# A change to a kernel

A Trainium2 kernel in raw Bass. Each change is traced through the code before it is run; then its result is given, and at the end why.

## The inputs

From the reference program:

~~~python
D_MODEL = 1024
BATCH = 1
SEQ = 128
DEPTH = 2
DEC_BATCH = 1
DEC_SEQ = 512
PAST_LEN = 128
GRID_W = 64
N_EVEN = (DEPTH + 1) // 2
N_ODD = DEPTH // 2
ADA_CHUNKS = 6
EPS = 1e-6
HY_WIDTH = D_MODEL // 2
HY_ORDER = 2
HY_BANDS = 16
HY_EMB = 1 + 2 * HY_BANDS
HY_FFN = 64
S5_WIDTH = D_MODEL // 2
S5_CH = 16
S5_GROUPS = S5_WIDTH // S5_CH
S5_P = 64
ML_WIDTH = D_MODEL
ML_HEADS = 8
ML_DH = ML_WIDTH // ML_HEADS
ML_CHUNK = 128
PK_HEADS = 8
PK_DQ = 256
PK_HALF = PK_DQ // 2
N_KEYS = 128
N_EXPERTS = N_KEYS * N_KEYS
PK_TOPK = 16
PEER_BLOCK = 128
kernel_name = 'hyena_s5_mlstm_peer_diffusion_step'
~~~

The reference program's inputs, by name, type and shape:

~~~text
x_prompt: float32 [1, 128, 1024]
x_sample: float32 [1, 512, 1024]
state_s5_re: float32 [1, 1, 2, 32, 64]
state_s5_im: float32 [1, 1, 2, 32, 64]
state_mlstm_C: float32 [1, 1, 2, 8, 128, 128]
state_mlstm_n: float32 [1, 1, 2, 8, 128]
state_mlstm_m: float32 [1, 1, 2, 8]
c: float32 [1, 1024]
c_ctx: float32 [1024]
norm_g: float32 [2, 2, 1024]
ada_w: float32 [2, 1024, 6144]
ada_b: float32 [2, 6144]
final_g: float32 [1024]
ev_w_in: float32 [1, 1024, 2048]
hy_conv_w: float32 [1, 3, 1536]
hy_conv_b: float32 [1, 1536]
hy_w1: float32 [1, 33, 64]
hy_b1: float32 [1, 64]
hy_w2: float32 [1, 64, 64]
hy_b2: float32 [1, 64]
hy_w3: float32 [1, 64, 2048]
hy_freq: float32 [1, 64]
hy_decay: float32 [1, 2048]
hy_bias: float32 [1, 2, 512]
s5_a_re: float32 [1, 2, 32, 64]
s5_a_im: float32 [1, 2, 32, 64]
s5_b_re: float32 [1, 2, 32, 64, 16]
s5_b_im: float32 [1, 2, 32, 64, 16]
s5_c_re: float32 [1, 2, 32, 16, 64]
s5_c_im: float32 [1, 2, 32, 16, 64]
s5_log_step: float32 [1, 2, 32]
s5_d: float32 [1, 512]
s5_glu_w: float32 [1, 512, 512]
s5_glu_b: float32 [1, 512]
ev_w_out: float32 [1, 1024, 1024]
od_w_in: float32 [1, 1024, 4128]
od_gate_b: float32 [1, 4, 8]
ml_conv_w: float32 [1, 3, 2048]
ml_conv_b: float32 [1, 2048]
ml_norm_g: float32 [1, 1024]
od_w_out: float32 [1, 1024, 1024]
pk_w_q: float32 [2, 1024, 2048]
pk_keys: float32 [2, 8, 2, 128, 128]
pk_u: float32 [2, 16384, 1024]
pk_v: float32 [2, 16384, 1024]
~~~

## The kernel

This version passes the check below. Parts that the changes do not touch are left out, as marked.

~~~python
import math
from contextlib import ExitStack, contextmanager
import numpy as np
import concourse.bass as bass
from concourse import mybir
F32 = mybir.dt.float32
U32 = mybir.dt.uint32
I32 = mybir.dt.int32
ALU = mybir.AluOpType
ACT = mybir.ActivationFunctionType
AX = mybir.AxisListType
P = 128
D = 1024
# ... lines 14 to 30 left out
class Line:
    def __init__(self, eng, sem):
        self.eng, self.sem, self.n, self.at = eng, sem, 0, 0
    def then(self, ins, mark=None):
        self.count(ins)
        self.settle(mark)
    def count(self, ins):
        self.n += 1
        ins.then_inc(self.sem, 1)
        return self.n
    def settle(self, mark=None, upto=None):
        if mark is None:
            self.eng.wait_ge(self.sem, self.at + (upto or self.n))
        else:
            wait_apart(self.eng, self.sem, self.at + self.n, mark)
    @contextmanager
    def loop(self, start, stop, per):
        before, was = self.n, self.at
        assert isinstance(was, int)
        with self.eng.Fori(start, stop) as i:
            self.at, self.n = was + before + (i - start) * per, 0
            yield i
# ... lines 53 to 59 left out
def stage(nc, *names):
    sems = [nc.alloc_semaphore(numbered(n)) for n in names]
    with ExitStack() as ctx:
        yield ctx, sems
# ... lines 64 to 66 left out
def carried(nc, *names):
    sems = [nc.alloc_semaphore(numbered(n)) for n in names]
    yield sems
# ... lines 70 to 80 left out
HEADS = 8
TOPK = 16
SLOTS = HEADS * TOPK
CODES = 2 * HEADS
# ... lines 85 to 93 left out
OWN_STEPS = SLOTS // WAYS
# ... lines 95 to 115 left out
PAIRS_KEPT = 65
UNIT_STEPS = (OWN_STEPS, SLOTS, SLOTS)
UNIT_AT = (0, OWN_STEPS, OWN_STEPS + SLOTS)
UNIT_SLOTS = OWN_STEPS + 2 * SLOTS
# ... lines 120 to 129 left out
    return maker(g) == "A"
def before(g):
    return sum(maker(k) == maker(g) for k in range(g))
def dots_by(k):
    return min(P, max(AHEAD + EXTRA + min(k + 1, AHEAD), AHEAD + k + 1))
PLACE_U, PLACE_V = [CODES + c for c in range(AHEAD + EXTRA)], []
for k in range(P):
    PLACE_V.append(CODES + len(PLACE_U) + len(PLACE_V))
    if dots_by(k) > len(PLACE_U):
        PLACE_U.append(CODES + len(PLACE_U) + len(PLACE_V))
def block_of_dots(c):
    return PLACE_U[c]
def block_of_sums(c):
    return PLACE_V[c]
def dots_with(k):
    return range(dots_by(k - 1) if k else AHEAD + EXTRA, dots_by(k))
SIDE_STEPS = 5
def passes_by(c):
    return c + 1 + dots_by(c) - AHEAD - EXTRA
def rows_by(c):
    return min(ROWS, ROWS_BEFORE + (ROWS - ROWS_BEFORE) * passes_by(c) // passes_by(ROWS_DONE))
def chunk_of_row(n):
    return next(c for c in range(P) if rows_by(c) > n)
FOLD_AT = chunk_of_row(last_row(("v", 0))) + 2
def experts(nc, T, ps, X, mod, gates, ident, layer, shared, HT, H, blk, first_blocks, out):
    names = [f"row_in{b}" for b in range(RING)]
    blocks = [f"block_in{b}" for b in range(BLOCKS)]
    with stage(nc, "next_in", "x_final", "squared", "ms_ready", "rooted", "h_ready",
               "turned", "next_out", "sum_done", "y_ready", "y_out", "block_used", "q_out", "scored", "score_used", "exp_in", "exp_out",
               "dve_line", "iota_done", "distances", "hot_by_act", "hot_by_dve", "cols_set", "cols_turned", "cols_out", "hot_first",
               "hot_second", "spread", "spread_out", "gates_put0", "gates_put1", "gates_got0",
               "gates_got1", "dots_out", "weighed", "idx_ready", "row_used", "own_dots", "own_gelu", "own_sum", "fold_done", "fold_out",
               "g_free", "g_in", *names, *blocks) as (
            ctx, (next_in, x_final, squared, ms_ready, rooted, h_ready, turned, next_out,
                  sum_done, y_ready, y_out, block_used,
                  q_out, scored, score_used, exp_in, exp_out, dve_line, iota_done, distances, hot_by_act, hot_by_dve, cols_set,
                  cols_turned, cols_out, hot_first, hot_second, spread, spread_out, gates_put0,
                  gates_put1, gates_got0, gates_got1, dots_out, weighed, idx_ready, row_used,
                  own_dots, own_gelu, own_sum, fold_done, fold_out, g_free, g_in, *rings)):
        row_in, block_in = rings[:RING], rings[RING:]
        gates_put, gates_got = (gates_put0, gates_put1), (gates_got0, gates_got1)
        cand = buf(ctx, nc, "sums", [P, HEADS, 2 * P])
        rest = buf(ctx, nc, "rest", [P, NT * P])
        top = buf(ctx, nc, "top_value", [P, NT, CODES, TOPK])
        where = buf(ctx, nc, "top_index", [P, NT, CODES, TOPK], U32)
        best_of = buf(ctx, nc, "best_value", [P, ND, HEADS, TOPK])
        at_of = buf(ctx, nc, "best_at", [P, ND, HEADS, TOPK], U32)
        picked = buf(ctx, nc, "picked", [P, NT, 3, SLOTS])
        cols = buf(ctx, nc, "picked_T", [P, ND, 3, P])
        iota17 = buf(ctx, nc, "iota17", [P, TOPK + 1])
        iota128 = buf(ctx, nc, "iota128", [P, P])
        e_sum = buf(ctx, nc, "exp_sum", [P, HEADS])
        idx = buf(ctx, nc, "expert", [P, UNIT_SLOTS], U32)
        dots = buf(ctx, nc, "own_dots", [P, UNIT_SLOTS])
        act_w = buf(ctx, nc, "expert_weight", [P, UNIT_SLOTS])
        own_gate = buf(ctx, nc, "own_gate", [P, OWN_STEPS])
        fold = buf(ctx, nc, "fold", [P, OWN])
        rows = buf(ctx, nc, "expert_rows", [P, RING, D])
        acc = buf(ctx, nc, "acc", [P, 2, D])
        dense_act = buf(ctx, nc, "dense_act", [P, AHEAD, DENSE])
        ms = buf(ctx, nc, "mean_square", [P, NT])
        root = buf(ctx, nc, "root", [P, NT])
        block = ctx.enter_context(nc.Block())
        wt = cols[:, :, :, :].rearrange("p z a t -> p (z a t)")[:, 0:WEIGHED * DENSE].rearrange(
            "p (b t) -> p b t", t=DENSE)
        at_part = act_w[:, UNIT_AT[1]:UNIT_SLOTS].rearrange("p (a s) -> p a s", a=2).bitcast(U32)
        shifted = rest[:, 2 * P:4 * P].rearrange("p (a s) -> p a s", a=2).bitcast(U32)
        folded = picked[:, 0:ND].rearrange("p z a s -> p (z a s)")[:, 0:D]
        keys = shared[:, 0:2 * D].rearrange("p (c n) -> p c n", c=CODES)
        HTR = shared[:, 2 * D:4 * D].rearrange("p (k t) -> p k t", k=KD)
        first_hot, second_hot = (rows[:, 4 * b:4 * b + 4, :].rearrange(
            "p b (t n) -> p (b t) n", n=P) for b in range(2))
        staged = [shared[:, b * 2 * D:(b + 1) * 2 * D].rearrange("p (g t j) -> p g t j", t=BATCH,
                                                                j=KEYS_A_GROUP) for b in range(2)]
        gate_in = [shared[:, b * 3 * D:b * 3 * D + DENSE * KEYS_A_GROUP] for b in range(2)]
        gate_of = [g.rearrange("p (t j) -> p t j", j=KEYS_A_GROUP) for g in gate_in]
        g_row = cand[:, :, :].rearrange("p (g h) n -> p g (h n)", g=2)
        gain, scale, shift = rows[:, 5, :], rows[:, 6:8, :], rows[:, 8:10, :]
        junk = rows[:, 0, :]
        HTN = shared[:, 0:KD * TOK].rearrange("p (k t) -> p k t", k=KD)
# ... lines 210 to 217 stand in the diff
        def scores(c):
            return ps[:, (4 + 2 * (c % 2)) * HALF:(4 + 2 * (c % 2)) * HALF + NT * P].rearrange(
                "p (t n) -> p t n", t=NT)
        def hot(hots, n, count=1):
            at_ = n % HOTS
            return hots[:, at_, :] if count == 1 else hots[:, at_:at_ + count, :]
        def activation_of(c):
            if AHEAD <= c < AHEAD + EXTRA:
                return more_act[:, c - AHEAD, :]
            return dense_act[:, (c if c < AHEAD else c - EXTRA) % AHEAD, :]
        def e_of(i):
            return picked[:, i, 2, :].rearrange("p (h k) -> p h k", h=HEADS)
        def part_of(first, size, q):
            return (first // size + q) % (P // size) * size
        def dense_dots(c):
            bank = c % 2 if c < EARLY[ND] else 6 + c % 2
            return ps[:, bank * HALF:bank * HALF + DENSE]
        fold_bank = (6 + dots_with(FOLD_AT)[0] % 2) * HALF
        @block.sync
        def _(sp):
            def load(n, src):
                b = n % BLOCKS
                if n >= BLOCKS:
                    sp.wait_ge(block_used, n - BLOCKS + 1)
                    sp.dma_start(blk[:, b, :], src).then_inc(block_in[b], 16)
            for c in range(CODES):
                load(c, W[c])
            for c in range(AHEAD + EXTRA):
                load(block_of_dots(c), U[c])
            for c in range(P):
                if c == 1:
                    for b in range(2):
                        sp.wait_ge(gates_put[b], 16 * batches // 2)
                    for b in range(2):
                        sp.dma_start(gate_in[b], gates[b].rearrange("i t j -> i (t j)")
                                     ).then_inc(gates_got[b], 16)
                elif c > KEYS_A_GROUP and c % KEYS_A_GROUP == BLOCKS // 2 and c + KEYS_A_GROUP < P:
                    g = c // KEYS_A_GROUP + 1
                    sp.wait_ge(weighed, KEYS_A_GROUP * (g - 1))
                    sp.dma_start(gate_in[g % 2], gates[g].rearrange("i t j -> i (t j)")
                                 ).then_inc(gates_got[g % 2], 16)
                if c == 5 * KEYS_A_GROUP:
                    sp.wait_ge(g_free, 1)
                    for g in range(2):
                        sp.dma_start(g_row[:, g, :], mod_row(mod, layer, g, 5)).then_inc(g_in, 16)
                load(block_of_sums(c), V[c * P:(c + 1) * P, :])
                for n in dots_with(c):
                    load(block_of_dots(n), U[n])
            sp.wait_ge(row_used, ROWS)
            g_next = T["norm_g"][1, 0] if layer == 0 else T["final_g"]
            sp.dma_start(gain, g_next.partition_broadcast(P)).then_inc(next_in, 16)
            for g in range(2 - 2 * layer):
                for dst, n in ((scale, 1), (shift, 0)):
                    sp.dma_start(dst[:, g, :], mod_row(mod, 1, g, n)).then_inc(next_in, 16)
            if layer == 1:
                for j, t in enumerate(LAST):
                    sp.wait_ge(y_ready, j + 1)
                    sp.dma_start(out[t * P:(t + 1) * P, :], X[:, t, :]).then_inc(y_out, 16)
                sp.wait_ge(y_out, 16 * NT)
        @block.gpsimd
        def _(pool):
            pool.iota(iota17[:], pattern=[[1, TOPK + 1]], base=0, channel_multiplier=0,
                      allow_small_or_imprecise_dtypes=True).then_inc(iota_done, 1)
            pool.iota(iota128[:], pattern=[[1, P]], base=0, channel_multiplier=0,
                      allow_small_or_imprecise_dtypes=True).then_inc(iota_done, 1)
            pool.wait_ge(iota_done, 2)
            for z in range(ND):
                pool.wait_ge(cols_out, z + 1)
                for t in range(min(P, DENSE - z * P)):
                    n = z * P + t
                    if maker(n // 4) != "P":
                        continue
                    if n % 4 == 0 and n >= HOTS:
                        pool.wait_ge(spread, n + 4 - HOTS)
                    pool.tensor_scalar(hot(first_hot, n), iota128[:],
                                       cols[:, z, 0, t:t + 1], None, ALU.is_equal
                                       ).then_inc(hot_first, 1)
            pool.wait_ge(spread, DENSE)
            for phase in PHASES:
                kind, u = phase
# ... lines 298 to 308 left out
        def _(act):
# ... lines 310 to 401 left out
            def square(j):
# ... lines 403 to 407 left out
                act.activation(junk, X[:, LAST[j], :], ACT.Square,
# ... lines 409 to 437 left out
        def _(pe):
# ... lines 439 to 472 left out
            def columns(z):
# ... lines 474 to 476 left out
                for a in range(3):
                    at_ = (4 + z % 2) * HALF + a * P
                    mm = pe.transpose(ps[:, at_:at_ + P], picked[:, z, a, :], ident[:])
# ... lines 480 to 564 left out
            if layer == 0:
                pe.wait_ge(dots_out, P)
                for j in range(NT):
                    next_turn(j)
        @block.vector
        def _(dve):
            line = Line(dve, dve_line)
            dve.wait_ge(iota_done, 2)
            def search(step, src, left, values, places):
                if step == 0:
                    return dve.max(values[:, 0:8], src)
                if step == 1:
                    dve.max_index(places[:, 0:8], values[:, 0:8], src)
                    return dve.match_replace(left, values[:, 0:8], src, LOWEST)
                if step == 2:
                    return dve.max(values[:, 8:16], left)
                return dve.max_index(places[:, 8:16], values[:, 8:16], left)
            def by_code(c):
                dve.wait_ge(scored, c + 1)
                for step in range(4):
                    for i in range(NT):
                        ins = search(step, scores(c)[:, i, :], rest[:, i * P:(i + 1) * P],
                                     top[:, i, c, :], where[:, i, c, :])
                    line.then(ins)
                dve.sem_inc(score_used, 1)
            wide = [P, HEADS, TOPK, TOPK]
            def pairs(i):
                return top[:, i].rearrange("p (h a) k -> p h a k", a=2)
            def by_head_dense(h):
                for at_, a, many, few in BLOCKS_OF_PAIRS:
                    shape = [P, ND, many, few]
                    line.count(dve.tensor_tensor(
                        cand[:, 0:ND, at_:at_ + many * few].rearrange("p z (a b) -> p z a b", a=many),
                        top[:, 0:ND, 2 * h, a:a + many].unsqueeze(3).to_broadcast(shape),
                        top[:, 0:ND, 2 * h + 1, 0:few].unsqueeze(2).to_broadcast(shape), ALU.add))
                for step in range(4):
                    line.settle()
                    for z in range(ND):
                        line.count(search(step, cand[:, z, 0:PAIRS_KEPT], cand[:, 4 + z, 0:PAIRS_KEPT],
                                          best_of[:, z, h, :], at_of[:, z, h, :]))
                line.settle()
            def by_head(i):
                best, at = best_of[:, 0], at_of[:, 0]
                pair = pairs(i)
                line.settle()
                left = rest[:, 0:HEADS * PAIRS_KEPT].rearrange("p (h n) -> p h n", h=HEADS)
                for at_, a, many, few in BLOCKS_OF_PAIRS:
                    shape = [P, HEADS, many, few]
                    line.count(dve.tensor_tensor(
                        cand[:, :, at_:at_ + many * few].rearrange("p h (a b) -> p h a b", a=many),
                        pair[:, :, 0, a:a + many].unsqueeze(3).to_broadcast(shape),
                        pair[:, :, 1, 0:few].unsqueeze(2).to_broadcast(shape), ALU.add))
                    yield
                for step in range(4):
                    line.settle()
                    for h in range(HEADS):
                        line.count(search(step, cand[:, h, 0:PAIRS_KEPT], left[:, h, :], best[:, h, :],
                                          at[:, h, :]))
                        yield
                yield from experts_of(i, best, at)
            def experts_of(i, best, at):
                pair = pairs(i)
                line.settle()
                dve.tensor_tensor(e_of(i), best, best[:, :, 0:1].to_broadcast([P, HEADS, TOPK]),
                                  ALU.subtract).then_inc(exp_in, 1)
                yield
                flat = at.rearrange("p h k -> p (h k)")
                in_block, block_of = shifted[:, 0, :], shifted[:, 1, :]
                dve.tensor_scalar(in_block, flat, TOPK - 1, TOPK, ALU.bitwise_and, ALU.bitwise_or)
                line.count(dve.tensor_scalar(block_of, flat, 4, None, ALU.logical_shift_right))
                yield
                line.settle()
                line.count(dve.tensor_tensor(in_block, in_block, block_of, ALU.logical_shift_left))
                yield
                line.settle()
                dve.tensor_scalar(at_part[:, 0, :], in_block, 4, None, ALU.logical_shift_right)
                line.count(dve.tensor_scalar(at_part[:, 1, :], in_block, TOPK - 1, None,
                                             ALU.bitwise_and))
                yield
                line.settle()
# ... lines 645 to 669 stand in the diff
                if i >= ND:
                    at_ = UNIT_AT[i - ND + 1]
                    dve.scalar_tensor_tensor(
                        out=idx[:, at_:at_ + SLOTS], in0=picked[:, i, 0, :], scalar=float(P),
                        in1=picked[:, i, 1, :], op0=ALU.mult, op1=ALU.add).then_inc(idx_ready, 1)
                    yield
                if i == ND - 1:
                    for q in range(WAYS):
                        some = slice(q * OWN_STEPS, (q + 1) * OWN_STEPS)
                        ins = dve.scalar_tensor_tensor(
                            out=idx[q * OWN:(q + 1) * OWN, 0:OWN_STEPS],
                            in0=picked[P - OWN:P, i, 0, some], scalar=float(P),
                            in1=picked[P - OWN:P, i, 1, some], op0=ALU.mult, op1=ALU.add)
                    ins.then_inc(idx_ready, 1)
                    yield
                dve.wait_ge(exp_out, i + 1)
                line.then(dve.tensor_reduce(e_sum[:], e_of(i), AX.X, ALU.add))
                yield
                line.then(dve.reciprocal(e_sum[:], e_sum[:]))
                yield
                line.then(dve.tensor_tensor(
                    e_of(i), e_of(i), e_sum[:, :].unsqueeze(2).to_broadcast([P, HEADS, TOPK]), ALU.mult))
                if i < ND:
                    dve.sem_inc(cols_set, 1)
                if i == ND - 1:
                    for q in range(WAYS):
                        ins = dve.tensor_copy(
                            own_gate[q * OWN:(q + 1) * OWN, :],
                            picked[P - OWN:P, i, 2, q * OWN_STEPS:(q + 1) * OWN_STEPS])
                    line.count(ins)
                yield
            def second_hots(z):
                dve.wait_ge(cols_out, z + 1)
                for t in range(min(P, DENSE - z * P)):
                    n = z * P + t
                    if n % 4 == 0 and n >= HOTS:
                        dve.wait_ge(spread, n + 4 - HOTS)
                    if n % 4 == 0 and maker(n // 4) == "D":
                        dve.tensor_tensor(hot(first_hot, n, 4),
                                          iota128[:, :].unsqueeze(1).to_broadcast([P, 4, P]),
                                          cols[:, z, 0, t:t + 4].unsqueeze(2).to_broadcast(
                                              [P, 4, P]), ALU.is_equal).then_inc(hot_by_dve, 1)
                    dve.tensor_scalar(hot(second_hot, n), iota128[:],
                                      cols[:, z, 1, t:t + 1], cols[:, z, 2, t:t + 1],
                                      ALU.is_equal, ALU.mult).then_inc(hot_second, 1)
            def weigh(c):
                g = c // KEYS_A_GROUP
                if c % KEYS_A_GROUP == 0:
                    dve.wait_ge(gates_got[g % 2], 16 * (g // 2 + 1))
                dve.wait_ge(dots_out, c + 1)
                if c >= WEIGHED:
                    dve.wait_ge(block_used, block_of_sums(c - WEIGHED) + 1)
                dve.tensor_tensor(wt[:, c % WEIGHED, :], activation_of(c),
                                  gate_of[g % 2][:, :, c % KEYS_A_GROUP], ALU.mult
                                  ).then_inc(weighed, 1)
            def add_to_x(t):
                line.then(dve.tensor_tensor(X[:, t, :], X[:, t, :], acc[:, 0, :], ALU.add))
                dve.sem_inc(x_final, 1)
            def own_u(u):
                first = first_row(("u", u))
                for n in range(UNIT_STEPS[u]):
                    r, at_ = first + n, UNIT_AT[u] + n
                    dve.wait_ge(row_in[r % RING], 16 * (r // RING + 1))
                    dve.tensor_tensor_reduce(rows[:, r % RING, :], rows[:, r % RING, :],
                                             H[:, (u - 1) % 3, :], 1.0, 0.0, ALU.mult, ALU.add,
                                             dots[:, at_:at_ + 1]).then_inc(row_used, 1)
                    if n < UNIT_STEPS[u] - 1:
                        yield
                dve.wait_ge(row_used, first + UNIT_STEPS[u])
                dve.sem_inc(own_dots, 1)
                yield
            def own_v(u):
                first = first_row(("v", u))
                own = slice(UNIT_AT[u], UNIT_AT[u] + UNIT_STEPS[u])
                dve.wait_ge(own_gelu, u + 1)
                line.then(dve.tensor_tensor(act_w[:, own], act_w[:, own],
                                            picked[:, ND + u - 1, 2, :] if u else own_gate[:],
                                            ALU.mult))
                for n in range(UNIT_STEPS[u]):
                    r = first + n
# ... lines 750 to 758 left out
                    if n < UNIT_STEPS[u] - 1:
                        yield
# ... lines 761 to 771 left out
                yield
            def add_split():
# ... lines 774 to 785 left out
                line.settle()
# ... lines 787 to 796 left out
            def normalize(j):
# ... lines 798 to 804 left out
                if layer == 1:
                    dve.scalar_tensor_tensor(out=X[:, t, :], in0=X[:, t, :],
# ... lines 807 to 812 left out
                line.then(dve.scalar_tensor_tensor(out=h, in0=X[:, t, :], scalar=root[:, j:j + 1],
# ... lines 814 to 850 left out
            line.settle()
# ... lines 852 to 858 left out
HYW = 512
# ... lines 860 to 872 left out
def start(nc, T, ps, X, ident, cond_s, mod, KC, KS, spare, spare_rows, H):
    blocks = MOD_FIRST // HALF
    with stage(nc, "cond_in", "first_in", "small_in", "decay_in", "ada_in0", "ada_in1", "x_in",
# ... lines 876 to 927 left out
        def _(sp):
# ... lines 929 to 932 left out
            sp.dma_start(X[:], T["x"]).then_inc(x_in, 16)
# ... lines 934 to 1055 left out
        def _(act):
# ... lines 1057 to 1074 left out
            def squares(t):
# ... lines 1076 to 1078 left out
                for n, v in enumerate((A, B)):
# ... lines 1080 to 1082 left out
                line.settle()
# ... lines 1084 to 1106 left out
            for t in range(NT):
# ... lines 1108 to 1110 left out
                act.activation(junk, X[:, t, :], ACT.Square,
# ... lines 1112 to 1131 left out
        def _(dve):
# ... lines 1133 to 1148 left out
            def taps(t):
# ... lines 1150 to 1161 left out
                line.count(dve.tensor_tensor(B[:, t], A[:, t], tmp[:], ALU.subtract))
                line.then(dve.tensor_tensor(A[:, t], A[:, t], tmp[:], ALU.add))
                dve.sem_inc(ab_ready, 1)
            for t in range(NT):
# ... lines 1166 to 1168 left out
                if t:
                    dve.tensor_tensor(X[:, t, :], X[:, t, :], pos[:, t - 1, :], ALU.add
                                      ).then_inc(x_ready, 1)
            def spectrum(n):
# ... lines 1173 to 1178 left out
                line.count(dve.tensor_tensor(K[:, 2 + 2 * a, o, :], even, odd, ALU.subtract))
                line.settle()
                dve.sem_inc(dft_out, 1)
            def first_norm(t):
                g = group_of(t)
                line.then(dve.scalar_tensor_tensor(out=H[:, t, :], in0=X[:, t, :],
# ... lines 1185 to 1197 left out
            line.settle()
# ... lines 1199 to 1212 left out
            dve.tensor_tensor(own_norm.rearrange("p (r q) c -> p r q c", q=4),
                              norm[:, :].unsqueeze(1).unsqueeze(1).to_broadcast([P, 4, 4, P]),
                              mask.unsqueeze(3).to_broadcast([P, 4, 4, P]), ALU.mult
# ... lines 1216 to 1220 left out
def reduce_turns(dve, line, arg, turn):
    hi = 6.28125
    line.then(dve.tensor_scalar(turn, arg, 1.0 / TWO_PI, ROUND, ALU.mult, ALU.add))
    line.then(dve.tensor_scalar(turn, turn, ROUND, None, ALU.subtract))
    line.then(dve.scalar_tensor_tensor(out=arg, in0=turn, scalar=-hi, in1=arg,
                                       op0=ALU.mult, op1=ALU.add))
    line.then(dve.scalar_tensor_tensor(out=arg, in0=turn, scalar=-(TWO_PI - hi),
                                       in1=arg, op0=ALU.mult, op1=ALU.add))
# ... lines 1229 to 1238 left out
def even_inputs(nc, T, ps, X, x_dram, H, HT, VG, US, KC, KS, ident, mats, bias, mats_in, s, spare):
    hyena, blocks = 3 * HYW // P, 16
    with stage(nc, "w_in0", "w_in1", "used", "x_out", "x_used", "taps_in", "conv_done", "turned",
# ... lines 1242 to 1263 left out
        outs = readouts_in(X)
        block = ctx.enter_context(nc.Block())
        @block.sync
        def _(sp):
            W = T["ev_w_in"]
            sp.dma_start(x_dram, X[:]).then_inc(x_kept, 16)
# ... lines 1270 to 1376 left out
        def _(dve):
# ... lines 1378 to 1383 left out
            line.settle()
# ... lines 1385 to 1390 left out
            def turns():
# ... lines 1392 to 1397 left out
                one(ts(w1, w1, ROUND, None, ALU.subtract))
                one(tt(phi, phi, w1, ALU.subtract))
                one(ts(w2, phi, 1536.0, None, ALU.add))
                one(ts(s.hl[:, 1, :], w2, 1536.0, None, ALU.subtract))
                one(tt(s.hl[:, 2, :], phi, s.hl[:, 1, :], ALU.subtract))
                one(dve.tensor_copy(s.hl[:, 0, :], phi))
                dve.sem_inc(phi_set, 1)
            def decays():
# ... lines 1406 to 1409 left out
                one(tt(s.kept[:], par[:, 3:5, :], s.r4[:, :].unsqueeze(1).to_broadcast([P, 2, n]),
# ... lines 1411 to 1413 left out
            def powers():
# ... lines 1415 to 1419 left out
                for k, a, b in ((2, 1, 1), (3, 2, 1), (4, 2, 2)):
# ... lines 1421 to 1424 left out
                    line.count(tt(re(k), lr, li, ALU.subtract))
# ... lines 1426 to 1432 left out
                line.settle()
            def weights():
# ... lines 1435 to 1445 left out
                one(tt(fi, fi, w2, ALU.subtract))
                one(tt(fi, fi, w1, ALU.mult))
                wide = [P, n, S5C]
                fr_w, fi_w = (f.unsqueeze(2).to_broadcast(wide) for f in (fr, fi))
# ... lines 1450 to 1453 left out
                line.count(tt(B[:, 0], B[:, 0], B_turn[:, 1], ALU.subtract))
                one(tt(B[:, 1], B[:, 1], B_turn[:, 0], ALU.add))
            def inputs(m):
# ... lines 1457 to 1459 left out
                p_re, p_im = (pb[:, part, k, :].unsqueeze(3).to_broadcast(size) for part in range(2))
                b_re, b_im = (B[:, part, k, :].unsqueeze(2).to_broadcast(size) for part in range(2))
                for part, (f1, f2, op) in enumerate(((p_re, p_im, ALU.subtract),
# ... lines 1463 to 1466 left out
            def readouts(m):
                size, k = [P, 8, T4 + 1, S5C], slice(8 * m, 8 * m + 8)
                t1, t2 = (t.rearrange("p (k s j) -> p k s j", k=8, j=S5C) for t in (part1, part2))
                p_re, p_im = (pc[:, part, k, :].unsqueeze(3).to_broadcast(size) for part in range(2))
                c_re, c_im = (C[:, part, k, :].unsqueeze(2).to_broadcast(size) for part in range(2))
                line.count(tt(t1, c_re, p_re, ALU.mult))
                one(tt(t2, c_im, p_im, ALU.mult))
                one(tt(outs[:, 0, k], t1, t2, ALU.subtract))
                line.count(tt(t1, c_re, p_im, ALU.mult))
                one(tt(t2, c_im, p_re, ALU.mult))
                one(dve.scalar_tensor_tensor(out=outs[:, 1, k], in0=t1, scalar=-1.0, in1=t2,
                                             op0=ALU.mult, op1=ALU.subtract))
# ... lines 1479 to 1498 left out
def hyena_convolve(nc, ps, VG, KC, KS, MIXT, ident, mats, bias, mats_in):
    with stage(nc, "angles", "ctx_angles", "mixed", "ctx_mixed", "lines", "z_ready", "turned",
# ... lines 1501 to 1514 left out
        def _(pe):
            pe.wait_ge(mats_in, 80)
            for o in range(2):
                if o:
                    pe.wait_ge(z_ready, NT * (o - 1) + NT - 1)
                for a in range(HALVES):
                    if o and a:
                        pe.wait_ge(z_ready, NT * o)
                    for e in range(2):
                        for j, m in enumerate((cf, sf)):
# ... lines 1525 to 1530 left out
                def back(a):
                    for e in range(2):
                        for b in range(HALVES):
                            at = (HALVES * e + b) * HALF
                            for j, m in enumerate((ci, si)):
# ... lines 1536 to 1543 left out
                for j, m in enumerate((cf, sf)):
# ... lines 1545 to 1549 left out
                for j, m in enumerate((ci, si)):
# ... lines 1551 to 1553 left out
            for n, t in enumerate((1, 2, 3, 4, 0)):
# ... lines 1555 to 1562 left out
        def _(act):
# ... lines 1564 to 1570 left out
            for n, t in enumerate((1, 2, 3, 4, 0)):
# ... lines 1572 to 1576 left out
        def _(dve):
            line = Line(dve, dve_line)
            tt = dve.tensor_tensor
            wide = [P, 2, 2, HYW]
            dve.wait_ge(mats_in, 80)
            def latent(o, a):
# ... lines 1583 to 1586 left out
                line.then(tt(CS[:, 1], even, OD[:], ALU.subtract))
                dve.sem_inc(odd_used, 1)
                both = slice(1 + 2 * a, 3 + 2 * a)
                T1 = SD[:, a]
                line.count(tt(T1, CS[:], KC[:, both, o, :].unsqueeze(2).to_broadcast(wide),
                              ALU.mult))
                line.then(tt(T2[:], CS[:], KS[:, both, o, :].unsqueeze(2).to_broadcast(wide),
                             ALU.mult))
                line.count(tt(CS[:, :, 0, :], T1[:, :, 0, :], T2[:, :, 1, :], ALU.subtract))
                line.then(tt(CS[:, :, 1, :], T1[:, :, 1, :], T2[:, :, 0, :], ALU.add))
                line.count(tt(SD[:, a, 0], CS[:, 0], CS[:, 1], ALU.add))
                line.then(tt(SD[:, a, 1], CS[:, 0], CS[:, 1], ALU.subtract))
                dve.sem_inc(mixed, 1)
            def context(o):
# ... lines 1601 to 1603 left out
                line.count(tt(CS[:, 0], found, KC[:, 0, o, :].unsqueeze(1).to_broadcast(by), ALU.mult))
                line.then(tt(T2[:, 0], found, KS[:, 0, o, :].unsqueeze(1).to_broadcast(by), ALU.mult))
                line.count(tt(RC[:, 0, :], CS[:, 0, 0, :], T2[:, 0, 1, :], ALU.subtract))
# ... lines 1607 to 1616 left out
            for o in range(2):
# ... lines 1618 to 1620 left out
                for n, t in enumerate((1, 2, 3, 4, 0)):
# ... lines 1622 to 1627 left out
LAT_CHUNKS = LAT // T4
# ... lines 1629 to 1632 left out
def exact_exp(dve, one, out, x, n, y, bits):
    one(dve.tensor_scalar(n, x, 1.0 / math.log(2.0), ROUND, ALU.mult, ALU.add))
    one(dve.tensor_scalar(n, n, ROUND, None, ALU.subtract))
# ... lines 1636 to 1648 left out
def readouts_in(X):
    return X[:, :, :].rearrange("p t d -> p (t d)").rearrange(
# ... lines 1651 to 1664 left out
def s5(nc, T, ps, X, x_dram, US, before, MIXT, room, ident, s, out_re, out_im, cond_s, mod, glu_w,
       glu_b, glu_in, x_in):
    with stage(nc, "dve_line", "act_line", "pool_line", "b_cleared", "c_cleared", "a_cleared", "begins", "b_set", "diag_set", "c_set", "a_set", "angle_set", "table_set", "t_raw",
# ... lines 1668 to 1683 left out
        outs = readouts_in(X)
# ... lines 1685 to 1714 left out
        wide = [P, 8, LAT_CHUNKS]
        def factors(m):
            return (hl[:, c, quad(m)].unsqueeze(2).to_broadcast(wide) for c in range(3))
# ... lines 1718 to 1720 left out
        def _(sp):
# ... lines 1722 to 1747 left out
            sp.dma_start(X[:], x_dram).then_inc(x_in, 16)
# ... lines 1749 to 1756 left out
        def _(pool):
# ... lines 1758 to 1762 left out
            def angles(m):
                s = steps[:, :].unsqueeze(1).to_broadcast(wide)
                both, hi, lo = factors(m)
                pool.wait_ge(table_set, 2 * m)
                one(pool.tensor_tensor(turns[:], s, both, ALU.mult))
# ... lines 1768 to 1771 left out
                one(pool.tensor_tensor(ang[:], ang[:], turns[:], ALU.subtract))
# ... lines 1773 to 1775 left out
            def decays(m):
                if m:
                    pool.wait_ge(scan_done, 2 * m)
                for a, z in PARTS:
                    ins = pool.tensor_copy(A[:, :, a + 1:z],
                                           r4[:, quad(m)].unsqueeze(2).to_broadcast(
# ... lines 1782 to 1784 left out
            for m in range(1, QUADS):
                angles(m)
                line.settle()
# ... lines 1788 to 2015 left out
        def _(dve):
# ... lines 2017 to 2021 left out
            def first_angles():
                s = steps[:, :].unsqueeze(1).to_broadcast(wide)
                both, hi, lo = factors(0)
                one(tt(turns[:], s, both, ALU.mult))
# ... lines 2026 to 2029 left out
                one(tt(ang[:], ang[:], turns[:], ALU.subtract))
# ... lines 2031 to 2035 left out
            dve.tensor_tensor(diag[:], ident[0:2 * S5C, 0:2 * S5C].unsqueeze(1).to_broadcast(
                [2 * S5C, PAIRS, 2 * S5C]),
                s.d32[:, :].unsqueeze(2).to_broadcast([2 * S5C, PAIRS, 2 * S5C]), ALU.mult
# ... lines 2039 to 2045 left out
            def turn_in(m):
# ... lines 2047 to 2050 left out
                line.settle()
# ... lines 2052 to 2055 left out
                line.settle()
                dve.sem_inc(l_used, 1)
                line.count(tt(W[0][:], W[0][:], W[1][:], ALU.add))
                one(tt(W[2][:], W[2][:], W[3][:], ALU.subtract))
# ... lines 2060 to 2063 left out
                line.settle()
            def scans(m):
                b = m % 2
                cos, sin = trig[:, b, 0], trig[:, b, 1]
                line.settle()
# ... lines 2069 to 2078 left out
                line.settle()
                times(W[1], W[3], sin)
                line.settle()
# ... lines 2082 to 2084 left out
                line.settle()
# ... lines 2086 to 2088 left out
                for part, (x, y, op) in enumerate(((W[0], W[1], ALU.subtract),
                                                   (W[2], W[3], ALU.add))):
                    for n, (a, z) in enumerate(PARTS):
# ... lines 2092 to 2099 left out
                line.settle()
# ... lines 2101 to 2139 left out
def project_and_norm(nc, T, ps, MIXT, w, w_in, X, mod, layer, shared, HT, H, blk, first_blocks, ident,
                     room, x_in):
    with stage(nc, "g_in", "rows_in", "mm_done", "bank_free", "x_line", "dve_line", "x_ready",
# ... lines 2143 to 2172 left out
        def _(pe):
# ... lines 2174 to 2185 left out
            for i, t in enumerate(ORDER):
# ... lines 2187 to 2201 left out
        def _(act):
# ... lines 2203 to 2210 left out
            for i, t in enumerate(ORDER):
# ... lines 2212 to 2214 left out
                act.activation(junk, X[:, t, :], ACT.Square,
# ... lines 2216 to 2220 left out
        def _(dve):
# ... lines 2222 to 2224 left out
            for i, t in enumerate(ORDER):
                g = group_of(t)
                for c in range(2):
# ... lines 2228 to 2234 left out
                    dve.tensor_tensor(X[:, t, col], X[:, t, col], tmp[:, col], ALU.add
# ... lines 2236 to 2238 left out
                if i == 0:
# ... lines 2240 to 2243 left out
                    line.settle()
# ... lines 2245 to 2251 left out
                line.then(dve.scalar_tensor_tensor(out=h_of(i), in0=X[:, t, :],
# ... lines 2253 to 2255 left out
MLH = 8
VN = P + 1
KINDS = 4
def mlstm_inputs(nc, T, ps, HT, wg, ident, QK, VX, O, negM, COLS, KEEP, out_m):
# ... lines 2260 to 2263 left out
    with stage(nc, "in_done", "mm_done", "raw_ready", "abs_done", "e_ready", "ln_done", "x_ready",
# ... lines 2265 to 2417 left out
        def _(dve):
# ... lines 2419 to 2435 left out
            for d in range(2):
                way = (lambda a: a) if d == 0 else (lambda a: a[:, ::-1])
                dve.scalar_tensor_tensor(out=lf[:, d, :], in0=way(raw[:, 2 + d, :]), scalar=0.0,
                                         in1=way(e[:, d, :]), op0=ALU.min, op1=ALU.subtract)
# ... lines 2440 to 2442 left out
            wide = [MLH, 2 * NT, P]
            one(dve.tensor_tensor_scan(b[:], keeper, flat(lf[:, :, :]), 0.0, ALU.mult, ALU.add))
            one(tt(w[:], flat(ig), b[:], ALU.subtract))
# ... lines 2446 to 2450 left out
            for step in range(NT):
                both = [((0, None), (1, 2), (2, 3), (3, 4), (4, None))[step],
                        ((4, None), (0, 1), (1, 2), (2, 3), (3, None))[step]]
                for d, (c, after) in enumerate(both):
                    ins = tt(ML[:, d, c:c + 1], mp[:, d, c:c + 1], last(M, d * NT + c), ALU.max)
                one(ins)
                for d, (c, after) in enumerate(both):
# ... lines 2458 to 2460 left out
                if both[0][1] is not None:
                    for d, (c, after) in enumerate(both):
                        ins = dve.tensor_copy(mp[:, d, after:after + 1], mn[:, d, c:c + 1])
                    one(ins)
            mpw = flat(mp[:, :, :]).unsqueeze(2).to_broadcast(wide)
            mlw = flat(ML[:, :, :]).unsqueeze(2).to_broadcast(wide)
            tt(chunks(X4[:, 0, :]), chunks(w[:, :]), mlw, ALU.subtract)
            one(tt(chunks(M), chunks(M), mpw, ALU.max))
            tt(chunks(X4[:, 1, :]), mpw, chunks(M), ALU.subtract)
            dve.scalar_tensor_tensor(out=X4[:, 2, :], in0=b[:], scalar=-1.0, in1=M,
                                     op0=ALU.mult, op1=ALU.subtract)
            one(tt(kp[:], flat(mp[:, :, :]), flat(ML[:, :, :]), ALU.subtract))
# ... lines 2473 to 2476 left out
            for d in range(2):
                way = (lambda a: a) if d == 0 else (lambda a: a[:, ::-1])
                for kind, row in enumerate(rows):
# ... lines 2480 to 2482 left out
            one(tt(diag[:], ident[0:MLH, 0:MLH].unsqueeze(1).to_broadcast(w8),
                   kp[:, :].unsqueeze(2).to_broadcast(w8), ALU.mult))
# ... lines 2485 to 2504 left out
def mlstm_cells(nc, T, ps, QK, KT, VX, HM, negM, COLS, KEEP, ident, out_C, out_n, w_at, w_out_in):
    with stage(nc, "cn_in", "v_ones", "mask_line", "mask_done", "keys_turned", "keys_out", "pair_set",
# ... lines 2507 to 2537 left out
        def col(kind, p, i):
            a, z = (kind * 2 * NT + d * NT + t for d, t in enumerate(tiles(i)))
# ... lines 2540 to 2569 left out
        def _(act):
# ... lines 2571 to 2576 left out
            for n, (p, i) in enumerate(steps):
# ... lines 2578 to 2593 left out
        def _(pe):
# ... lines 2595 to 2606 left out
            def scores(p, i):
                if i == 0:
                    pe.wait_ge(pair_set, p + 1)
                for d, t in enumerate(tiles(i)):
                    tile = slice(t * P, (t + 1) * P)
                    pe.matmul(es[:, d, :, 0, :], ident[:],
                              mask[:, d, :].unsqueeze(1).to_broadcast([P, 2, P]),
# ... lines 2614 to 2620 left out
            def weighted(out, lhs, p, i):
                for d, t in enumerate(tiles(i)):
# ... lines 2623 to 2628 left out
            for n, (p, i) in enumerate(steps):
# ... lines 2630 to 2634 left out
                if i:
# ... lines 2636 to 2638 left out
                    for d, t in enumerate(tiles(i)):
# ... lines 2640 to 2648 left out
        def _(dve):
# ... lines 2650 to 2657 left out
            def weigh_keys(p, i):
                for d, t in enumerate(tiles(i)):
                    ins = tt(kw[:, d], KT[:, t, heads(p), :],
                             col(1, p, i)[:, d, :].unsqueeze(2).to_broadcast([P, 2, P]), ALU.mult)
# ... lines 2662 to 2668 left out
            for n, (p, i) in enumerate(steps):
                if 0 < i < last:
                    a, z = i, NT + (NT - 1 - tiles(i)[1])
                    kept = KEEP[:, a:z + 1:z - a, heads(p)].unsqueeze(3).to_broadcast(full)
# ... lines 2673 to 2677 left out
                if i < last:
                    dve.wait_ge(added_done, kept_states(p, i) + 1)
                    if i:
                        dve.wait_ge(share_done, last * p + i)
                        line.settle()
# ... lines 2683 to 2707 left out
                for d, t in enumerate(tiles(i)):
                    out = HM[:, t, heads(p), :]
                    row = found[:, d, :, 0:P]
                    by = den[:, d].to_broadcast([P, 2, P])
# ... lines 2712 to 2723 left out
def finish_and_project(nc, T, ps, HM, O, MIXT, w_at, w_in, X, mod, shared, HT, H, blk, first_blocks,
                       ident, w_room, rows):
    layer = 1
    with stage(nc, "norm_in", "g_in", "rows_in", "late_in", "head_ms", "head_root", "mixed", "turned",
# ... lines 2728 to 2817 left out
        def _(act):
# ... lines 2819 to 2834 left out
            def row_roots(i):
                act.wait_ge(x_ready, i + 1)
                act.activation(junk, X[:, ORDER[i], :], ACT.Square,
# ... lines 2838 to 2854 left out
        def _(dve):
            line = Line(dve, dve_line)
            one, tt = line.then, dve.tensor_tensor
            def mix(i):
# ... lines 2859 to 2861 left out
                one(dve.tensor_reduce(mh[:, i, :], squares, AX.X, ALU.add))
# ... lines 2863 to 2866 left out
                one(tt(HM[:, t], HM[:, t], mh[:, i, :].unsqueeze(2).to_broadcast([P, MLH, P]),
# ... lines 2868 to 2874 left out
            for i, t in enumerate(ORDER):
# ... lines 2876 to 2878 left out
                for c in range(2):
# ... lines 2880 to 2886 left out
                    tt(X[:, t, col], X[:, t, col], tmp[:, col], ALU.add).then_inc(x_line, 1)
# ... lines 2888 to 2902 left out
                one(dve.scalar_tensor_tensor(out=h_of(i), in0=X[:, t, :], scalar=root[:, i:i + 1],
# ... lines 2904 to 2907 left out
def trunk(nc, T, O):
# ... lines 2909 to 2912 left out
    with ExitStack() as ctx:
        ps = ctx.enter_context(nc.psum_tensor("banks", [P, 8 * HALF], F32))
        X = buf(ctx, nc, "X", [P, NT, D])
# ... lines 2916 to 2925 left out
        with ExitStack() as c1:
# ... lines 2927 to 2930 left out
            with ExitStack() as c0:
# ... lines 2932 to 2934 left out
                start(nc, T, ps, X, ident, cond_s, mod, KC, KS,
# ... lines 2936 to 2940 left out
                with ExitStack() as c2:
                    HT = buf(c2, nc, "HT", [P, KD, TOK])
                    par = S5Parameters(scans, nc)
                    even_inputs(nc, T, ps, X, x_dram, H, HT, VG, US, KC, KS, ident, mats, bias, mats_in, par,
# ... lines 2945 to 2950 left out
            s5(nc, T, ps, X, x_dram, US, before_chunks, MIXT, room, ident, par, O["s5_re"], O["s5_im"],
# ... lines 2952 to 2957 left out
            project_and_norm(nc, T, ps, MIXT, w_out, w_in0, X, mod, 0, shared, HT, H, blk, first0,
                             ident, [room[:, i, :] for i in range(11)], x_back)
        experts(nc, T, ps, X, mod, gates, ident, 0, shared, HT, H, blk, first0, None)
        held.close()
        with ExitStack() as c1:
# ... lines 2963 to 2972 left out
            with ExitStack() as c2:
# ... lines 2974 to 2987 left out
                finish_and_project(nc, T, ps, HM, O_, MIXT, w_at, w_in1, X, mod, shared, HT, H, blk,
# ... lines 2989 to 2991 left out
        experts(nc, T, ps, X, mod, gates, ident, 1, shared, HT, H, blk, first1, O["y"])
# ... lines 2993 to 3088 left out
~~~

## The check

Each version is built for the chip and then run in the instruction-level simulator with its race detector on. The run must end, and the outputs must be finite and agree with the reference within bounds. A version can fail by a data race, a semaphore race, a deadlock, NaN or inf, wrong values, a read of memory that it has not written, or a refusal by the build. The simulator fills memory that was never written with NaN and refuses most reads of bytes that still belong to an earlier tile.

## Change 1, to the kernel above

~~~diff
--- before.py
+++ after.py
@@ -210,8 +210,10 @@
         more_act = acc[:, :, :].rearrange("p b d -> p (b d)")[:, 0:EXTRA * DENSE].rearrange(
             "p (b t) -> p b t", t=DENSE)
         qc = [dense_act[:, 2 * c:2 * c + 2, :].rearrange("p b n -> p (b n)") for c in range(2)]
-        at_f = rest[:, 0:2 * P].rearrange("p (a s) -> p a s", a=2)
-        pick = cand[:, :, :].rearrange("p h (k j) -> p h k j", j=TOPK)
+        masks = [rest[:, 2 * n * P:2 * (n + 1) * P].rearrange("p (a s) -> p a s", a=2).bitcast(U32)
+                 for n in range(2)]
+        halves = cand[:, :, :].rearrange("p (a c) n -> p a (c n)", a=2).rearrange(
+            "p a (h k j) -> p a h k j", h=HEADS, j=8)
         table_u, table_v = T[f"pk_u{layer}"], T[f"pk_v{layer}"]
         U, V, W = T[f"pk_u_turned{layer}"], table_v, T[f"pk_w_q{layer}"]
         batches = DENSE // BATCH
@@ -645,25 +647,41 @@
                 line.count(dve.tensor_tensor(at_part[:, 1, :], at_part[:, 1, :], block_of,
                                              ALU.logical_shift_right))
                 yield
-                dve.tensor_copy(top[:, i], where[:, i])
+                line.count(dve.tensor_copy(top[:, i], where[:, i]))
+                for n, bit in enumerate((8, 4)):
+                    line.count(dve.tensor_scalar(masks[n], at_part, bit, None, ALU.bitwise_and))
+                yield
                 line.settle()
-                line.count(dve.tensor_copy(at_f, at_part))
+                eight = [P, HEADS, TOPK, 8]
+                for a in range(2):
+                    line.count(dve.tensor_copy(halves[:, a], pair[:, :, a, 0:8].unsqueeze(2).to_broadcast(eight)))
+                    yield
+                line.settle()
+                for a in range(2):
+                    line.count(dve.copy_predicated(
+                        halves[:, a], masks[0][:, a, :].rearrange("p (h k) -> p h k", h=HEADS).unsqueeze(
+                            3).to_broadcast(eight),
+                        pair[:, :, a, 8:16].unsqueeze(2).to_broadcast(eight)))
+                    yield
+                line.settle()
+                many = 2 * SLOTS
+                left = cand[:, :, :].rearrange("p h n -> p (h n)").rearrange("p (s j) -> p s j", j=8)
+                line.count(dve.copy_predicated(
+                    left[:, :, 0:4], masks[1].rearrange("p a s -> p (a s)").unsqueeze(2).to_broadcast(
+                        [P, many, 4]), left[:, :, 4:8]))
+                line.count(dve.tensor_scalar(masks[0], at_part, 2, None, ALU.bitwise_and))
                 yield
-                many = [P, SLOTS, TOPK]
-                one_of = pick.rearrange("p h k j -> p (h k) j")
-                for a in range(2):
-                    line.settle()
-                    line.count(dve.tensor_tensor(
-                        one_of, iota17[:, 1 - a:1 - a + TOPK].unsqueeze(1).to_broadcast(many),
-                        at_f[:, a, :].unsqueeze(2).to_broadcast(many), ALU.is_equal))
-                    yield
-                    line.settle()
-                    line.count(dve.tensor_tensor(
-                        pick, pick, pair[:, :, a, :].unsqueeze(2).to_broadcast(wide), ALU.mult))
-                    yield
-                    line.settle()
-                    line.count(dve.tensor_reduce(picked[:, i, a, :], one_of, AX.X, ALU.add))
-                    yield
+                line.settle()
+                line.count(dve.copy_predicated(
+                    left[:, :, 0:2], masks[0].rearrange("p a s -> p (a s)").unsqueeze(2).to_broadcast(
+                        [P, many, 2]), left[:, :, 2:4]))
+                line.count(dve.tensor_scalar(masks[1], at_part, 1, None, ALU.bitwise_and))
+                yield
+                line.settle()
+                both = picked[:, i, 0:2, :].rearrange("p a s -> p (a s)")
+                line.then(dve.tensor_copy(both, left[:, :, 0]))
+                line.count(dve.copy_predicated(both, masks[1].rearrange("p a s -> p (a s)"), left[:, :, 1]))
+                yield
                 line.settle()
                 if i == NT - 1:
                     dve.sem_inc(g_free, 1)
~~~

### Trace

1. The diff in order.
   - Hunk 1 drops `at_f` (`rest[:, 0:2 * P]`) and `pick`. It adds `masks[0]` and `masks[1]`, U32 views of `rest[:, 0:256]` and `rest[:, 256:512]`, each [P, 2, 128]. It also adds `halves`, a view of `cand` shaped [P, 2, 8, 16, 8].
   - Hunk 2a makes the copy `top[:, i] <- where[:, i]` counted, follows it with two `bitwise_and` instructions `masks[n] <- at_part & (8, 4)`, then yields. The `line.settle()` that stood directly after the copy now comes after those instructions.
   - Hunk 2b fills `halves` with ranks 0..7 and overwrites with ranks 8..15 under bit 8.
   - Hunk 2c folds `left` [P, 256, 8] under bits 4 and 2, rebuilding `masks[0]` and `masks[1]` for bits 2 and 1.
   - Hunk 2d copies `left[:, :, 0]` to `picked[:, i, 0:2]` and predicates `left[:, :, 1]` over it.
   - Removed: the `is_equal`, multiply and reduce passes with `iota17`, and their settles.

2. Sizes of the new views. `cand` is [P, 8, 256], so 2048 words. Split with a=2 it gives 4·256 = 1024 words each, and 8·16·8 = 1024. `left` is 256 slots of 8, again 2048. The slot order of `left` is (a, h, k). `masks[n]` flattened is (a, s) with s = (h, k), so both run in the same order. Each mask view is 256 words. Nothing runs past a buffer: `rest` holds NT·P words, and `by_head` already uses 8·65 = 520 of them. No space is added.

3. Aliases. `masks[1]` is exactly the storage of `shifted`, whose halves are `in_block` and `block_of`. The last reader of `block_of` is `line.count(dve.tensor_tensor(at_part[:, 1, :], at_part[:, 1, :], block_of, ALU.logical_shift_right))`. `masks[0]` takes the old place of `at_f`; `by_head`'s `left` also lies there, but its last search is settled at the head of `experts_of`. `at_part` lies in `act_w` and stays readable for all four masks.

4. Hunk 2a on the Vector queue, with n as the Line count after the shift:
   - the shift writes `at_part[:, 1, :]`, count n;
   - `yield`;
   - the copy `top <- where`, count n+1;
   - `masks[0] <- at_part & 8`, count n+2, reading both halves of `at_part`;
   - `masks[1] <- at_part & 4`, count n+3, reading both halves and writing over `block_of`;
   - `yield`, then `line.settle()`.
   
   Is there a wait for count n before n+2 reads? `Line.count` only increments; `wait_ge` is issued by `settle`. The nearest settle before is the one in front of the shift, which covers n−1 at most. The nearest after follows n+3. In the old text `line.settle()` stood between the shift and `dve.tensor_copy(at_f, at_part)`, so that read was ordered.

5. Does the queue's own order close it? The Vector page of the Trainium skill warns that the drain between two Vector instructions is no data-visibility fence and that a same-engine read after write is unsafe without a semaphore. It also says one intervening Vector instruction removed the stale data in measurement, and here the `top` copy intervenes. That is an observation about timing, not an ordering a detector can use. The surrounding kernel waits on every such dependency: `reduce_turns` uses `line.then` throughout, and `by_head` settles before each search step. So `at_part[:, 1, :]` is read with no wait ordering the write. `masks[1]` also overwrites `block_of` with no wait on its reader.

6. Could the consumer of the generator put a wait at the `yield` after the shift? The driver of `experts_of` lies in lines 814 to 850, which are left out. Nothing printed inside the generator supplies one. A plain drain of the generator would leave it unordered.

7. The rest of the waits. After `settle`, the two `halves` copies read `top`, whose copy is counted as n+1, so that is covered. A settle precedes the bit-8 predicates. A further settle precedes the bit-4 fold, and that same group rewrites `masks[0]`, whose readers were just settled. The bit-2 fold follows a settle, and `masks[1]` is rewritten after its bit-4 reader was settled. The last settle precedes `line.then(dve.tensor_copy(both, left[:, :, 0]))`, and `then` waits before the predicate on `both`. Only the mask builds lack their wait.

8. Legality. All operands are in SBUF and begin at partition 0, so no quadrant differs. The masks are 4-byte integers. The widest pattern is [P, 8, 16, 8]. The fold's destination `left[:, :, 0:4]` and source `left[:, :, 4:8]` are disjoint, as are 0:2 with 2:4. The Trainium skill lists `CopyPredicated` among Vector instructions but does not say which mask dtypes it takes; no refusal is visible here.

9. Values. Does the bit tree pick the element that the one-hot picked? Old: for a = 0 the comparison used `iota17[:, 1:17]`, that is 1..16; for a = 1 it used 0..15. So `at_part[:, 0]` should be rank + 1. Run position 0: `in_block = (0 & 15) | 16 = 16` and `block_of = 0`; the shift leaves 16, and 16 >> 4 = 1. The rank wanted is 0, and the old comparison matched 1 at j = 0. In general the value is ((16 + lo) << b) >> 4 = 2^b + ((lo << b) >> 4).

10. New tree for that value: bits 8, 4 and 2 are zero and bit 1 is set, so `left[:, :, 1]` is taken, rank 1 instead of 0. A value of 16 would give rank 0. For a = 1, lo = 3 and b = 0 give 3, which is right. The diff contains no subtraction of 1, and the printed lines before the shift contain none. So the first half of every expert index comes from the neighbouring rank. Those indices are finite and in range but wrong; they feed `idx` and the first column of `picked`.

11. Later neighbours. `g_free` is raised after the final settle, so the loads into `g_row`, which aliases `cand`, remain behind the last fold. `idx` reads `picked` after the same settle. Neither path can hang.

12. Weighing. Two faults stand. The missing wait between the `at_part[:, 1]` shift and the mask builds is met while the simulator runs, at the first `experts_of`, with the race detector on. The rank + 1 offset would show only when outputs are compared. The race is therefore met first, unless the unseen driver waits at that yield or the detector accepts same-engine order; in that case wrong values follow. The forecast is a data race, with wrong values as the second candidate.

Verdict before the run: it fails with a data race (chance of passing: 3 in 100).

### Result

The version failed with a data race.

~~~text
RaceCondition: Single-core race (core 0)
READ(expert_weight_0) without proper synchronization with prior op WRITE(expert_weight_0) which is DVE instruction #1139, but this READ is only synchronized with DVE instructions through #1138.
Prior Instruction I-12491 : DVE TensorTensor wait:S[dve_line_5]>=196 out=[dt.uint32@expert_weight_0_set+192:[[320, 128], [1, 128]]] in=[dt.uint32@expert_weight_0_set+192:[[320, 128], [1, 128]], dt.uint32@rest_0_set+384:[[640, 128], [1, 128]]] op=AluOpType.logical_shift_right  update:S[dve_line_5]++1
Current Instruction I-12493 : DVE TensorScalarPtr out=[dt.uint32@rest_0_set:[[640, 128], [1, 256]]] in=[dt.uint32@expert_weight_0_set+64:[[320, 128], [1, 256]], 8] op0=AluOpType.bitwise_and reverse0=False op1=AluOpType.bypass reverse1=False apply_transpose=False is_tensor_scalar_addr=False is_scalar_tensor_tensor=False is_tensor_tensor_scan=False negate_second_output=False  update:S[dve_line_5]++1
~~~

## Trying a fix

Steps 4 and 5 found this race: #1139 is the shift writing `at_part[:, 1, :]` in `expert_weight_0`, and I-12493 is the `masks[0]` build with 8, synchronised only through #1138. Steps 9 and 10 found the hidden rank + 1. A settle and a subtraction are needed.

~~~diff
--- before.py
+++ after.py
@@ -645,7 +645,9 @@
                 yield
                 line.settle()
+                line.count(dve.tensor_scalar(at_part[:, 0, :], at_part[:, 0, :], 1, None, ALU.subtract))
                 line.count(dve.tensor_tensor(at_part[:, 1, :], at_part[:, 1, :], block_of,
                                              ALU.logical_shift_right))
                 yield
+                line.settle()
                 line.count(dve.tensor_copy(top[:, i], where[:, i]))
                 for n, bit in enumerate((8, 4)):
~~~

The settle counts both the shift and the subtraction before any mask reads `at_part`, and it also frees `block_of` for `masks[1]`. Values 1 to 16 become ranks 0 to 15, which four bits hold. The subtraction touches only the settled first half. The remaining risks are a refusal of integer subtraction or of the predicated masks, and a left-out driver that depends on the number of yields; each seems small. Chance of passing: 82 in 100.

The patched version passed the check.

The pass confirms both edits together; neither was run alone, and the patched version was not run on a chip. The settle cures the race and leaves the bit tree whole. Placed before the `top` copy, it also orders that copy after the shift, which the copy does not need. The subtraction mends a value fault that no run showed separately. No other printed place needs mending.

## Why change 1 failed

By the message the read had no proper synchronization, and by the Trainium skill's VectorE page the automatic drain does not make a same-engine read after write safe; here it needed a wait or an explicit drain. Before the change, the settle in front of `dve.tensor_copy(at_f, at_part)` gave the wait. The change put the mask builds between the shift and the next settle. Apart from this race, the new bit tree has to allow for the offset that `iota17[:, 1:17]` absorbed; the patch does so by subtracting 1. Harm on a chip is unclear: one intervening Vector instruction removed stale reads in the skill's measurement, which is no guarantee.

The trace in hindsight. Step 4 decided it, and step 5 rightly refused to treat the intervening copy as an order. Step 6 rested on the left-out driver; "only synchronized with DVE instructions through #1138" settles that no wait came from there.

Step 10 is false in "So the first half of every expert index comes from the neighbouring rank". With `PAIRS_KEPT = 65`, position 64 gives b = 4, lo = 0 and value 16, so rank 0 is taken in place of 15. The rest of the offset argument in steps 9 and 10 holds, but its effect on outputs was not run.

The mask dtype doubt in step 8 is settled for the check by the patched version: its U32 masks, with values of 8, 4, 2 or 1 where the bit is set, pass.

To carry over. When a change inserts Vector instructions between a write and an existing `line.settle()`, check whether any of them reads that write. Counting an instruction waits for nothing; the wait that `settle` issues orders the read. When a one-hot lookup becomes a bit tree, recheck any offset that the old comparison table absorbed.
